# A change to a kernel

A Trainium2 kernel in raw Bass for eight cores. Each change is traced through the code before it is run; then its result is given, and at the end why.

## The inputs

From the reference program:

~~~python
D_MODEL = 1024
BATCH = 1
SEQ = 512
DEPTH = 2
N_MIXERS = 2
HEAD_DIM = 64
N_HEADS = D_MODEL // HEAD_DIM
DILATED_GROUPS = ((128, 1), (512, 4), (2048, 16))
N_GROUPS = len(DILATED_GROUPS)
ROPE_THETA = 500000.0
ROPE_DIM = HEAD_DIM // 4
BLK = 64
CONV_WIDTH = 3
FFN_HIDDEN = -(-8 * D_MODEL // (3 * 256)) * 256
NORM_EPS = 1e-6
NEG_INF = -1e30
kernel_name = "hybrid_dilated_attn_shortconv_adaln_encoder"
_drawn_inputs = setup_inputs
def setup_inputs(seed: int = 0) -> dict:
    key = jax.random.key(seed)
    ks = jax.random.split(key, 16)
    D, F = D_MODEL, FFN_HIDDEN
    n_a = (DEPTH + N_MIXERS - 1) // N_MIXERS
    n_b = DEPTH // N_MIXERS
    nrm = lambda k, shape, fan: jax.random.normal(k, shape, jnp.float32) * (fan ** -0.5)
    return {
        "x": jax.random.normal(ks[0], (BATCH, SEQ, D), jnp.float32),
        "c": jax.random.normal(ks[1], (BATCH, D), jnp.float32),
        "attn_w_qkv": nrm(ks[2], (n_a, D, N_GROUPS * 3 * D), D),
        "attn_w_o": nrm(ks[3], (n_a, D, D), D),
        "conv_w_in": nrm(ks[4], (n_b, D, 3 * D), D),
        "conv_w": nrm(ks[5], (n_b, CONV_WIDTH, D), CONV_WIDTH),
        "conv_w_out": nrm(ks[6], (n_b, D, D), D),
        "ada_w": nrm(ks[7], (DEPTH, D, 6 * D), D),
        "ada_b": 0.02 * jax.random.normal(ks[8], (DEPTH, 6 * D), jnp.float32),
        "norm_mix_g": 1.0 + 0.02 * jax.random.normal(ks[9], (DEPTH, D), jnp.float32),
        "norm_ffn_g": 1.0 + 0.02 * jax.random.normal(ks[10], (DEPTH, D), jnp.float32),
        "ffn_w_in": nrm(ks[11], (DEPTH, D, 2 * F), D),
        "ffn_w_out": nrm(ks[12], (DEPTH, F, D), F),
        "final_g": 1.0 + 0.02 * jax.random.normal(ks[13], (D,), jnp.float32),
    }
def setup_inputs(seed=0):
    import zlib
    import numpy as np
    out = dict(_drawn_inputs(seed))
    spreads = {}
    factors = {'norm_ffn_g': 2.885, 'norm_mix_g': 3.16, 'final_g': 2.779}
    for name, (base, spread) in spreads.items():
        noise = np.random.default_rng([zlib.crc32(name.encode()), seed]).standard_normal(out[name].shape)
        drawn = base * np.exp(spread * noise) if base else spread * noise
        out[name] = __import__('jax').numpy.asarray(drawn.astype(out[name].dtype))
    for name, factor in factors.items():
        out[name] = (out[name] * factor).astype(out[name].dtype)
    return out
~~~

## The kernel

This version passes the check below. Parts that the changes do not touch are left out, as marked.

~~~python
from contextlib import ExitStack
import numpy as np
import concourse.bass as bass
from concourse import mybir
F32 = mybir.dt.float32
F32R = mybir.dt.float32r
ALU = mybir.AluOpType
ACT = mybir.ActivationFunctionType
AXIS = mybir.AxisListType
P = 128
CORES = 8
D = 1024
S = 512
KT = D // P
F = 2816
FT = F // P
DH = 64
HEADS = D // DH
GROUPS = 3
EPS = 1e-6
SCALE = DH ** -0.5
NEG = -1e30
OWN = S // CORES
T = OWN + 2
REACH = 64
DILATION = (1, 4, 16)
GROUP_ORDER = (1, 2, 0)
CLASSES = 4
PER = S // CLASSES
ROWS = P // CLASSES
FROM, NQ = 16, 17
TQ = CLASSES * NQ
W0 = CLASSES * 49
CHUNK0 = W0 // 2
LEFT = CLASSES * FROM + 1
NEAR = W0 // CLASSES
AS = slice(FROM, FROM + NQ)
KLEN = {1: S, 2: S, 0: W0}
KCOL = {1: 0, 2: S, 0: 2 * S}
KEYS = 2 * S + W0
SCOL = {1: 0, 2: PER, 0: 2 * PER}
SCORES = 2 * PER + W0
QUARTERS = 4
QF = D // QUARTERS
SLAB = KT * QF
HALF = D // 2
QHEADS = HEADS // QUARTERS
RING, MORE = 7, 13
HI = 2
ARING = 5
HEAD_SLOTS = (2, 3, 4, 5)
JOBS = 12
FIRST_JOBS = 2
JOB_VEC = (1, 0, 2, 3, 4, 5, 7, 6, 8, 9, 10, 11)
QUERIES = (("Q", 1), ("Q", 2), ("Q", 0))
VALUE_SLABS = (("V", 1), ("V", 2))
QUARTER_SLABS = (*QUERIES, ("K", 0), ("V", 0), ("K", 1), ("K", 2))
QUARTER_SLABS_LAST = (*QUERIES, ("K", 1), ("K", 0), ("K", 2))
TILES = (*(("Q", g, 0) for _, g in QUERIES), ("K", 0, 0), ("K", 0, 1), ("V", 0, 0),
         *(("K", g, part) for g in (1, 2) for part in (0, 1)))
TILES_LAST = (*(("Q", g, 0) for _, g in QUERIES), *(("K", g, part) for part in (0, 1) for g in (1, 0, 2)), ("V", 0, 0))
NT = len(TILES)
def qkv_stream():
    order = []
    for q in range(QUARTERS):
        last = q == QUARTERS - 1
        order += [(what, g, q) for what, g in (QUARTER_SLABS_LAST if last else QUARTER_SLABS)]
        if q:
            order += [(what, g, q - 1) for what, g in VALUE_SLABS]
        if last:
            order += [(what, g, q) for what, g in (("V", 0), *VALUE_SLABS)]
    return order
STREAM = qkv_stream()
SLAB_OF = {slab: n for n, slab in enumerate(STREAM)}
QKV_SLABS = len(STREAM)
ALL_TILES = TILES * (QUARTERS - 1) + TILES_LAST
QKV_TILES = len(ALL_TILES)
WO = QKV_SLABS
PAIRS = FT // 2
FFN_IN0 = WO + QUARTERS
FFN_OUT0 = FFN_IN0 + FT
CONV_IN = FFN_OUT0 + PAIRS
CONV_OUT = CONV_IN + 3 * QUARTERS
FFN_IN1 = CONV_OUT + QUARTERS
FFN_OUT1 = FFN_IN1 + FT
SLABS = FFN_OUT1 + PAIRS
SPLIT_SLABS = (("K", 1), ("K", 2))
SPLITS = [n for n in range(QKV_SLABS) if STREAM[n][:2] in SPLIT_SLABS]
SPLIT_NO = {n: i for i, n in enumerate(SPLITS)}
COLUMN_BANKS = 4
DOWN_BANK = 4
NORM_BANK = 6
SBANK, PTBANK, XBANK, OBANK, QBANK = 2, 4, 5, 7, 7
YBANKS = (4, 5, 6)
SH1, SC1, G1, SH2, SC2, G2 = (KT * n for n in range(6))
L1 = 6 * KT
GATES = (G1, G2, L1 + G1, L1 + G2)
SHIFTS = (SH2, L1 + SH1, L1 + SH2)
SCALES = (SC1, SC2, L1 + SC1, L1 + SC2)
ALL_T, OWN_T = slice(0, T), slice(1, OWN + 1)
COLS = (ALL_T, ALL_T, OWN_T, OWN_T)
GROUPS_OF = (QUARTERS, 2, QUARTERS, 2)
BEFORE = (0, 4, 6, 10)
SLOT_CHUNKS = ((0, 0, 1, 1, 1, 1, 2, 2, 3, 2), *((1, 0, 1, 1, 1, 2, 4, 3, 4, 3),) * 2, (1, 0, 1, 3, 2, 3, 3, 2, 4, 0),
               (0, 3, 3, 0, 2))
CHUNKS = [divmod(c, KT) for c in range(JOBS * KT)]
CHUNK_SLOT = [slot for slot, n in enumerate(sum(SLOT_CHUNKS, ())) for _ in range(n)]
CHUNK_LEAD = 4
HEAD_CHUNKS = FIRST_JOBS * KT
SLAB_0_AFTER = HEAD_CHUNKS - 4
assert len(CHUNK_SLOT) + HEAD_CHUNKS == len(CHUNKS)
def tile_slab(j):
    what, g, _ = ALL_TILES[j]
    return SLAB_OF[what, g, j // NT]
def last_tile(n):
    if n >= QKV_SLABS:
        return QKV_TILES + n - QKV_SLABS + 1
    return max(j for j in range(QKV_TILES) if tile_slab(j) == n) + 1
def chunk_buffers():
    slots, before, uses, last, count = [], [], [], {}, {}
    for c in range(JOBS * KT):
        slot = c % (ARING + 2 * len(HEAD_SLOTS)) if c < HEAD_CHUNKS else (c - HEAD_CHUNKS) % ARING
        slots.append(slot)
        before.append(last.get(slot))
        last[slot] = c
        count[slot] = count.get(slot, 0) + 1
        uses.append(count[slot])
    return slots, before, uses
ADA_SLOT, ADA_BEFORE, ADA_USE = chunk_buffers()
def head_chunks(slot):
    own = [ARING + 2 * HEAD_SLOTS.index(slot) + i for i in range(2)]
    return max(c for c in range(HEAD_CHUNKS) if ADA_SLOT[c] in own) + 1
def mix_steps():
    steps = []
    for q in range(QUARTERS - 1):
        steps += [(q, slice(0, 4), k, slice(2 * rp, 2 * rp + 2)) for k in range(KT) for rp in (0, 1)]
    for heads in (slice(0, 2), slice(2, 4)):
        steps += [(QUARTERS - 1, heads, k, slice(0, CLASSES)) for k in range(KT)]
    return steps
MIXES = mix_steps()
MIXES_TO = [max(i for i, step in enumerate(MIXES) if step[0] == q) + 1 for q in range(QUARTERS)]
def attention_slots():
# ... lines 143 to 145 left out
    for q in range(QUARTERS):
# ... lines 147 to 151 left out
        else:
            s, t, o, mixes = (-3, 0), (-1, -1, 2, 2), 4, ((0, 4), (1, 4), (2, 4), (3, 4))
        for i, slot in enumerate(s):
            at["S"].setdefault(base + slot, []).append(2 * q + i)
        for i, slot in enumerate(t):
            at["T"].setdefault(base + slot, []).append(QHEADS * q + i)
        for slot, n in mixes:
# ... lines 159 to 162 left out
AT = attention_slots()
SLOTS = max(AT["O"]) + 1
def release_time(n):
    if n >= QKV_SLABS:
        return SLOTS + n - QKV_SLABS + 1
    what, g, q = STREAM[n]
    if (what, g) in VALUE_SLABS:
        return min(slot for slot, quarters in AT["O"].items() if q in quarters) + 0.7
    return last_tile(n)
LAST_KEYS = QKV_TILES - 1
MORE_TIMES = (LAST_KEYS,) * 6 + (SLOTS - 1,) * 2 + (SLOTS - 0.3,) * 2 + (SLOTS,) * 3
assert len(MORE_TIMES) == MORE
def raw_buffers():
    free = {k: k - RING for k in range(RING)}
    free |= {RING + i: time for i, time in enumerate(MORE_TIMES)}
    slots, before, uses, times, last = [], [], [], [], {}
    for n in range(SLABS):
        slot = min(free, key=lambda k: (free[k], k))
# ... lines 181 to 187 left out
def hi_buffers():
    slots, before, last = {}, {}, {}
    for i, n in enumerate(SPLITS):
        slot = slots[n] = i % HI
        before[n] = last.get(slot)
        last[slot] = n
    return slots, before
RAW_SLOT, RAW_BEFORE, RAW_USE, RAW_TIME = raw_buffers()
HI_SLOT, HI_BEFORE = hi_buffers()
def chunk_time(c):
    before = ADA_BEFORE[c]
    free = CHUNK_SLOT[before - HEAD_CHUNKS] + 1 if before >= HEAD_CHUNKS else 0
    slot = CHUNK_SLOT[c - HEAD_CHUNKS]
    return max(free, slot - CHUNK_LEAD) - (0.5 if slot >= QKV_TILES else 0)
def chunks_before(n):
    return sum(chunk_time(c) < RAW_TIME[n] for c in range(HEAD_CHUNKS, len(CHUNKS)))
SPLIT_AHEAD = ((4, 6),) * (QUARTERS - 1) + ((1, 3),)
HIGHS_AT = {NT * q + slot: [SPLITS[2 * q + i]] for q in range(QUARTERS) for i, slot in enumerate(SPLIT_AHEAD[q])}
AT["W"] = {QKV_TILES + 1: [WO, WO + 1], QKV_TILES + 2: [WO + 2], QKV_TILES + 3: [WO + 3]}
TURN_QUERIES = len(QUERIES)
def encoder(nc, xT, xown, cb, wstream, adaw, adab, gains, convw, masks, rope, ident, edges, yout):
    with ExitStack() as ctx:
        at = [(nc.sbuf_base + 63) // 64 * 64]
        def sb(name, shape, dt=F32):
            t = nc.alloc_sbuf_tensor_at(name, shape, dt, offset=at[0])
            at[0] += (4 * int(np.prod(shape[1:])) + 63) // 64 * 64
            return t
        def sem(name):
            return ctx.enter_context(nc.semaphore(name))
        ring_at = at[0]
        raw1 = sb("w_raw", [P, RING, SLAB])
        whi1_at = at[0]
        whi1 = sb("w_hi", [P, HI, SLAB], F32R)
# ... lines 221 to 228 left out
        K = sb("keys", [P, 2, KEYS])
        PT = sb("probs_t", [P, CLASSES, 2, QHEADS, NQ])
# ... lines 231 to 253 left out
        gain = sb("gains", [P, 5 * KT])
        aff = sb("mod_gain", [P, 4 * KT])
        cw = sb("conv_w", [P, 3 * KT])
        edge = sb("edges", [P, 2])
        idn = sb("ident", [P, P])
        eps = sb("eps", [P, 1])
        warm = sb("table_load", [1, 8])
        nmax = sb("neg_max", [P, 2])
        turn = sb("turn", [P, 2])
        den = sb("denom", [P, 2])
        rden = sb("denom_inv", [P, 2])
        assert at[0] <= nc.sbuf_usable_end, (at[0], nc.sbuf_usable_end)
        at[0] = ring_at
        wlo1 = sb("w_lo", [P, RING, SLAB], F32R)
        raw2 = []
        for i, a in enumerate((h_at, h_at + 4 * SLAB, h_at + 8 * SLAB, h_at + 12 * SLAB, whi1_at, whi1_at + 4 * SLAB,
                               tok_at, tok_at + 4 * SLAB, y_at, y_at + 4 * SLAB,
                               ada_at, ada_at + 4 * SLAB, ada_at + 8 * SLAB)):
            at[0] = a
            raw2.append(sb(f"w_raw_more{i}", [P, SLAB]))
        assert y_at + 8 * SLAB <= rope_at and ada_at + 12 * SLAB <= y_at
        at[0] = y_at
        xall = sb("x_all", [P, KT, S])
        assert at[0] <= rope_at
        at[0] = tok_at
        sqall = sb("squares_all", [P, KT, S])
        at[0] = k_at
        stdall = sb("rms_all", [P, 2, S])
        assert at[0] <= k_end
        at[0] = rot_at
        x = sb("x_own", [P, KT, T])
        assert at[0] <= rot_end
        at[0] = near_at
        squares = sb("squares", [P, KT, T])
        scaled = sb("x_scaled", [P, KT, T])
        h = sb("h_own", [P, KT, T])
        hid = sb("hidden", [P, FT, T])
        gate = sb("gate", [P, 2, 2, T])
        ctok = sb("conv_c", [P, 2, 2, T])
        cu = sb("conv_cu", [P, 2, 2, T])
        z = sb("conv_z", [P, 2, OWN])
        y_in = sb("conv_y", [P, KT, OWN])
        std = sb("rms", [P, T])
        rstd = sb("rms_inv", [P, T])
        assert at[0] <= ada_at
        ps = ctx.enter_context(nc.psum_tensor("ps", [P, 8, 512], F32))
        flat = ps[:, :, :].rearrange("p b n -> p (b n)")
        raw_in = [sem(f"raw_in{i}") for i in range(RING + MORE)]
        ada_in = [sem(f"ada_in{i}") for i in range(ARING + 2 * len(HEAD_SLOTS))]
        x_in = [sem(f"x_in{i}") for i in range(4)]
        xown_in = sem("xown_in")
        small_in = sem("small_in")
        ident_in = sem("ident_in")
        tables_in = sem("tables_in")
        cond_ready = sem("cond_ready")
        setup = sem("setup")
        zeroed = sem("zeroed")
        mod_ready = sem("mod_ready")
        sqall_ready = sem("sqall_ready")
        ssqall_ready = sem("ssqall_ready")
        stdall_ready = sem("stdall_ready")
        xnall_ready = sem("xnall_ready")
        gain_ready = sem("gain_ready")
        hall_ready = sem("hall_ready")
        hwin_ready = sem("hwin_ready")
        xt_done = sem("xt_done")
        xt_ready = sem("xt_ready")
        hhi_ready = sem("hhi_ready")
        hlo_dve = sem("hlo_dve")
        hi_ready = sem("hi_ready")
        lo_ready = sem("lo_ready")
        tile_done = sem("tile_done")
        qk_read = sem("qk_read")
        qk_ready = sem("qk_ready")
        v_ready = sem("v_ready")
        s_done = sem("s_done")
        s_read = sem("s_read")
        exp_done = sem("exp_done")
        prob_ready = sem("prob_ready")
        pt_done = sem("pt_done")
        pt_ready = sem("pt_ready")
        y_done = sem("y_done")
        y_ready = sem("y_ready")
        pv_done = sem("pv_done")
        o_ready = sem("o_ready")
        link_dve = sem("link_dve")
        gate_ready = sem("gate_ready")
        c_ready = sem("c_ready")
        cu_ready = sem("cu_ready")
        y_made = sem("y_made")
        x_upd = sem("x_upd")
        sq_ready = sem("sq_ready")
        ssq_ready = sem("ssq_ready")
        std_ready = sem("std_ready")
        h_ready = sem("h_ready")
        hid_ready = sem("hid_ready")
        fin_ready = sem("fin_ready")
        out_done = sem("out_done")
        down_half = sem("down_half")
        bank_of, bank_read, rotation, uses = {}, {}, {}, []
        for j, (what, g, part) in enumerate(ALL_TILES):
            q = j // NT
            if what == "Q":
                bank_of[j] = QBANK
            else:
                bank_of[j] = len(uses) % 2
                bank_read[j] = uses[-2] if len(uses) >= 2 else None
            if what == "K" or (what, g) == QUERIES[-1]:
                rotation[j] = len(rotation) + 1
            if what == "K":
                uses.append((qk_read, rotation[j]))
            elif what == "V":
                uses.append((v_ready, q + 1))
        QK_QUARTER = 1 + 2 * GROUPS
        def keys_ready(pair):
            q, half_ = divmod(pair, 2)
            return max(rotation[j] for j in range(q * NT, q * NT + NT) if ALL_TILES[j][::2] == ("K", half_))
        def hi(n, cols):
            return whi1[:, HI_SLOT[n], cols]
        def lo(n, cols):
            return wlo1[:, RAW_SLOT[n], cols]
        def raw(n, cols):
            i = RAW_SLOT[n]
            return raw1[:, i, cols] if i < RING else raw2[i - RING][:, cols]
        def ada(c):
            i = ADA_SLOT[c]
            if i < ARING:
                return aring[:, i, :]
            slot, a = divmod(i - ARING, 2)
            return raw1[:, HEAD_SLOTS[slot], a * D:a * D + D]
        def by_class(t, m):
            return t.rearrange("p (r m) -> p r m", m=m)
        def split(n):
            return n in SPLIT_NO
        def half(i):
            return slice(DH * i, DH * i + DH)
        def group(i, g):
            n = KT // GROUPS_OF[i]
            return range(n * g, n * g + n)
        def column_bank(n, first):
            return (n - first) % COLUMN_BANKS
        ALL = slice(0, SLAB)
        HALVES = (slice(0, SLAB // 2), slice(SLAB // 2, SLAB))
        FREED = ((tile_done, LAST_KEYS),) * 6 + ((y_done, len(MIXES)),) * 2 + ((pv_done, QUARTERS),) * 2 + (
            (mod_ready, JOBS * KT),) * 3
        block = ctx.enter_context(nc.Block())
        @block.sync
        def _(sp):
            def load_slab(n):
                slot = RAW_SLOT[n]
                before = RAW_BEFORE[n]
                if before is not None and (before >= QKV_SLABS or STREAM[before][:2] not in VALUE_SLABS):
                    sp.wait_ge(tile_done, last_tile(before))
                elif before is not None:
                    sp.wait_ge(pv_done, STREAM[before][2] + 1)
                elif slot in HEAD_SLOTS:
                    sp.wait_ge(mod_ready, head_chunks(slot))
                elif slot >= RING:
                    sp.wait_ge(*FREED[slot - RING])
                for c in HALVES:
                    sp.dma_start(raw(n, c), wstream[n][:, c]).then_inc(raw_in[slot], 16)
            def load_chunk(c):
                if ADA_BEFORE[c] is not None:
                    sp.wait_ge(mod_ready, ADA_BEFORE[c] + 1)
                sp.dma_start(ada(c), adaw[CHUNKS[c]]).then_inc(ada_in[ADA_SLOT[c]], 16)
            sp.dma_start(cond[:, :], cb).then_inc(small_in, 16)
            sp.dma_start(bias[:, :], adab).then_inc(small_in, 16)
            sp.dma_start(gain[:, :], gains).then_inc(small_in, 16)
            sp.dma_start(idn[:, :], ident).then_inc(ident_in, 16)
            for i in range(4):
                sp.dma_start(xall[:, 2 * i:2 * i + 2, :], xT[:, 2 * i:2 * i + 2, :]).then_inc(x_in[i], 16)
            for c in range(HEAD_CHUNKS):
                if c == SLAB_0_AFTER:
                    load_slab(0)
                load_chunk(c)
            load_slab(1)
            for dst, src in ((cosT, rope[0]), (sinT, rope[1]), (mask, masks), (cw, convw), (edge, edges)):
                sp.dma_start(dst[:, :], src).then_inc(tables_in, 16)
            c = HEAD_CHUNKS
            for n in range(2, SLABS):
                while c < HEAD_CHUNKS + chunks_before(n):
                    load_chunk(c)
                    c += 1
                load_slab(n)
                if n == WO + 1:
                    sp.wait_ge(qk_ready, QUARTERS * QK_QUARTER)
                    sp.dma_start(x[:, :, :], xown).then_inc(xown_in, 16)
            for i in range(2):
                sp.wait_ge(fin_ready, i + 1)
                sp.dma_start(yout[:, 4 * i:4 * i + 4, :], h[:, 4 * i:4 * i + 4, OWN_T]).then_inc(out_done, 16)
            sp.wait_ge(out_done, 32)
        @block.scalar
        def _(act):
            highs_done = [0]
            def highs(upto):
                for n in range(highs_done[0], upto + 1):
                    highs_done[0] = n + 1
                    if not split(n):
                        continue
                    if HI_BEFORE[n] is not None:
                        act.wait_ge(tile_done, last_tile(HI_BEFORE[n]))
                    act.wait_ge(raw_in[RAW_SLOT[n]], 16 * len(HALVES) * RAW_USE[n])
                    nc.scalar.copy(hi(n, ALL), raw(n, ALL)).then_inc(hi_ready, 1)
            act.wait_ge(small_in, 48)
            nc.scalar.activation(cond[:, :], cond[:, :], ACT.Silu).then_inc(cond_ready, 1)
            for k in range(KT):
                act.wait_ge(x_in[k // 2], 16)
                nc.scalar.activation(sqall[:, k, :], xall[:, k, :], ACT.Square).then_inc(sqall_ready, 1)
            act.wait_ge(setup, 1)
            act.wait_ge(ssqall_ready, 1)
            nc.scalar.activation(stdall[:, 0, :], ps[:, NORM_BANK, :], ACT.Sqrt, bias=eps[:, 0:1],
                                 scale=1.0 / D).then_inc(stdall_ready, 1)
            act.wait_ge(gain_ready, 1)
            for k in range(KT):
                act.wait_ge(xnall_ready, k + 1)
                act.wait_ge(mod_ready, KT + k + 1)
                shift, scale = modv[:, SH1 + k:SH1 + k + 1], aff[:, k:k + 1]
                nc.scalar.activation(by_class(hwin[:, k, :], NEAR), by_class(xall[:, k, :], PER)[:, :, 0:NEAR], ACT.Identity,
                                     bias=shift, scale=scale).then_inc(hwin_ready, 1)
                nc.scalar.activation(hh[:, k, :], xall[:, k, :], ACT.Identity, bias=shift, scale=scale).then_inc(hhi_ready, 1)
            def take_turned(k):
                act.wait_ge(xt_done, k + 1)
                nc.scalar.copy(htok[:, :, k * P:k * P + P],
                               ps[:, XBANK + k % 2, :].rearrange("p (r n) -> p r n", r=CLASSES)).then_inc(xt_ready, 1)
            def take_probs(hd):
                act.wait_ge(s_read, hd + 1)
                b = hd % 2
                nc.scalar.activation(probs[:, b, :], probs[:, b, :], ACT.Exp, bias=nmax[:, b:b + 1], scale=-1.0,
                                     accum_out=den[:, b:b + 1]).then_inc(exp_done, 1)
            def take_pt(hd):
                q, h = divmod(hd, QHEADS)
                act.wait_ge(pt_done, hd + 1)
                if h == 0 and q:
                    act.wait_ge(y_done, MIXES_TO[q - 1])
                    act.wait_ge(pv_done, q)
                bank = PTBANK + h % 2
                far = ps[:, bank, 0:2 * P].rearrange("p (g r n) -> p r g n", g=2, r=CLASSES)
                near = ps[0:CHUNK0, bank, 2 * P:4 * P].rearrange("p (c r n) -> p c r n", c=2, r=CLASSES)
                nc.scalar.copy(PT[:, :, :, h, :], far[:, :, :, 0:NQ]).then_inc(pt_ready, 1)
                nc.scalar.copy(PT0[:, h, :, :].rearrange("p c (r a) -> p c r a", r=CLASSES),
                               near[:, :, :, 0:NQ]).then_inc(pt_ready, 1)
            def take_mixed(i):
                q, heads, k, classes = MIXES[i]
                act.wait_ge(y_done, i + 1)
                if q:
                    act.wait_ge(pv_done, q)
                r, n = classes.stop - classes.start, heads.stop - heads.start
                src = ps[:, YBANKS[i % 3], 0:2 * r * n * NQ]
                dst = mixed[:, k, classes, :, :]
# ... lines 503 to 508 left out
            def take_o(q):
                act.wait_ge(pv_done, q + 1)
                nc.scalar.copy(o_all[:, 2 * q:2 * q + 2, :].rearrange("p i (a r) -> p i r a", r=CLASSES),
                               ps[:, OBANK, 0:2 * TQ].rearrange("p (i r a) -> p i r a", i=2, r=CLASSES)).then_inc(o_ready, 1)
            for j in range(SLOTS):
# ... lines 514 to 530 left out
                if j < QKV_TILES and ALL_TILES[j][0] == "V":
                    q = j // NT
                    act.wait_ge(tile_done, j + 1)
                    if q >= 2:
                        act.wait_ge(pv_done, q - 1)
                    nc.scalar.copy(V0[:, q % 2, :, :],
                                   ps[0:CHUNK0, bank_of[j], :].rearrange("p (a n) -> p a n", a=2)).then_inc(v_ready, 1)
            warmed = [0]
            def load_table(function):
                nc.scalar.activation(warm[:, warmed[0]:warmed[0] + 1], eps[0:1, 0:1], function)
                warmed[0] += 1
            def square(i):
                for g in range(GROUPS_OF[i]):
                    act.wait_ge(x_upd, BEFORE[i] + g + 1)
                    ks = slice(group(i, g).start, group(i, g).stop)
                    nc.scalar.activation(squares[:, ks, COLS[i]], x[:, ks, COLS[i]], ACT.Square).then_inc(sq_ready, 1)
                act.wait_ge(ssq_ready, i + 1)
                nc.scalar.activation(std[:, COLS[i]], ps[:, NORM_BANK, COLS[i]], ACT.Sqrt, bias=eps[:, 0:1],
                                     scale=1.0 / D).then_inc(std_ready, 1)
            def gates(layer, first):
                for i in range(PAIRS):
                    n, c = first + 2 * i, layer * PAIRS + i
                    act.wait_ge(tile_done, last_tile(n))
                    if c >= 2:
                        act.wait_ge(hid_ready, c - 1)
                    cols = COLS[1 + 2 * layer]
                    m = cols.stop - cols.start
                    nc.scalar.activation(gate[:, c % 2, :, cols],
                                         ps[:, column_bank(n, first), 0:2 * m].rearrange("p (a m) -> p a m", a=2),
                                         ACT.Silu).then_inc(gate_ready, 1)
            load_table(ACT.Sqrt)
            square(0)
            load_table(ACT.Silu)
            gates(0, FFN_IN0)
            load_table(ACT.Sqrt)
            square(1)
            for i in range(QUARTERS):
                n = CONV_IN + 3 * i
                act.wait_ge(tile_done, last_tile(n))
                if i >= 2:
                    act.wait_ge(cu_ready, i - 1)
                nc.scalar.copy(ctok[:, i % 2, :, :], ps[:, column_bank(n, CONV_IN), 0:2 * T].rearrange(
                    "p (a m) -> p a m", a=2)).then_inc(c_ready, 1)
# ... lines 574 to 579 left out
        def _(dve):
            links, lows_done = [0], [0]
            def link(ins):
                links[0] += 1
                ins.then_inc(link_dve, 1)
                dve.wait_ge(link_dve, links[0])
            def lows(upto):
                for n in range(lows_done[0], upto + 1):
                    lows_done[0] = n + 1
                    if not split(n):
                        continue
                    dve.wait_ge(hi_ready, SPLIT_NO[n] + 1)
                    nc.vector.tensor_tensor(lo(n, ALL), raw(n, ALL), hi(n, ALL).bitcast(F32),
                                            ALU.subtract).then_inc(lo_ready, 1)
            def chunk(c):
                job, k = CHUNKS[c]
                dve.wait_ge(ada_in[ADA_SLOT[c]], 16 * ADA_USE[c])
                m = KT * JOB_VEC[job] + k
                nc.vector.tensor_tensor_reduce(ada(c), ada(c), cond[:, :], 1.0, bias[:, m:m + 1], ALU.mult, ALU.add,
                                               modv[:, m:m + 1]).then_inc(mod_ready, 1)
            def mod_gain(i, vec):
                g = slice(KT * i, KT * i + KT)
                dve.wait_ge(mod_ready, KT * JOB_VEC.index(vec // KT) + KT)
                nc.vector.scalar_tensor_tensor(out=aff[:, g], in0=modv[:, vec:vec + KT], scalar=1.0, in1=gain[:, g],
                                               op0=ALU.add, op1=ALU.mult).then_inc(gain_ready, 1)
                dve.wait_ge(gain_ready, i + 1)
# ... lines 606 to 630 left out
            def rotate(j):
                count = rotation[j]
                what, g, part = ALL_TILES[j]
                dve.wait_ge(tile_done, j + 1)
                n = KLEN[g] if what == "K" else 2 * GROUPS * TQ
# ... lines 636 to 642 left out
                else:
                    to = K[:, part, KCOL[g]:KCOL[g] + n]
                    if not g:
                        src2, a2, b2 = (by_class(t, NEAR) for t in (src, a, b))
# ... lines 647 to 653 left out
            def masked(hd):
                b = hd % 2
                dve.wait_ge(s_done, hd // 2 + 1)
                if hd >= 2:
                    dve.wait_ge(pt_done, hd - 1)
                nc.vector.memset(turn[:, b:b + 1], 0.0)
                nc.vector.tensor_tensor_reduce(probs[:, b, :], ps[:, SBANK + b, 0:SCORES], mask[:, :], -SCALE, 3e38,
                                               ALU.add, ALU.min, nmax[:, b:b + 1]).then_inc(s_read, 1)
            def normalise(hd):
                b = hd % 2
                dve.wait_ge(exp_done, hd + 1)
                link(nc.vector.reciprocal(rden[:, b:b + 1], den[:, b:b + 1]))
                nc.vector.tensor_scalar(probs[:, b, :], probs[:, b, :], rden[:, b:b + 1], None,
                                        ALU.mult).then_inc(prob_ready, 1)
            dve.wait_ge(tables_in, 5 * 16)
            for j in range(SLOTS):
                chunks = [HEAD_CHUNKS + i for i, slot in enumerate(CHUNK_SLOT) if slot == j]
                for pair in AT["S"].get(j, ()):
                    masked(2 * pair)
# ... lines 673 to 687 left out
            def by_k(t, first, k, m):
                return t[:, first + k.start:first + k.stop].unsqueeze(2).broadcast_to([P, k.stop - k.start, m])
            def residual(i, g, bank):
                cols = COLS[i]
                m = cols.stop - cols.start
                for c, k in enumerate(group(i, g)):
                    last = nc.vector.scalar_tensor_tensor(out=x[:, k, cols], in0=ps[:, bank, c * m:c * m + m],
                                                          scalar=modv[:, GATES[i] + k:GATES[i] + k + 1],
                                                          in1=x[:, k, cols], op0=ALU.mult, op1=ALU.add)
                last.then_inc(x_upd, 1)
# ... lines 698 to 716 left out
            def gated(layer, first):
                cols = COLS[1 + 2 * layer]
                m = cols.stop - cols.start
                for i in range(PAIRS):
                    n, c = first + 2 * i + 1, layer * PAIRS + i
                    dve.wait_ge(tile_done, last_tile(n))
                    dve.wait_ge(gate_ready, c + 1)
                    nc.vector.tensor_tensor(hid[:, 2 * i:2 * i + 2, cols], gate[:, c % 2, :, cols],
                                            ps[:, column_bank(n, first), 0:2 * m].rearrange("p (a m) -> p a m", a=2),
                                            ALU.mult).then_inc(hid_ready, 1)
            def down(i, n):
                for g in range(2):
                    if g:
                        dve.wait_ge(tile_done, last_tile(n))
                    else:
                        dve.wait_ge(down_half, i // 2 + 1)
                    residual(i, g, DOWN_BANK + g)
            mod_gain(1, SC2)
            mod_gain(2, L1 + SC1)
            mod_gain(3, L1 + SC2)
            dve.wait_ge(xown_in, 16)
            for g in range(QUARTERS):
                dve.wait_ge(tile_done, last_tile(WO + g))
                residual(0, g, column_bank(WO + g, WO))
            norm(0)
            gated(0, FFN_IN0)
            down(1, CONV_IN - 1)
            norm(1)
            for i in range(QUARTERS):
                n, b = CONV_IN + 3 * i, i % 2
                dve.wait_ge(tile_done, last_tile(n + 1))
                dve.wait_ge(c_ready, i + 1)
                nc.vector.tensor_tensor(cu[:, b, :, :], ctok[:, b, :, :], ps[:, column_bank(n + 1, CONV_IN), 0:2 * T].rearrange(
                    "p (a m) -> p a m", a=2), ALU.mult).then_inc(cu_ready, 1)
                dve.wait_ge(cu_ready, i + 1)
                ends = cu[:, b, :, 0:T:T - 1]
                link(nc.vector.tensor_tensor(ends, ends, edge[:, :].unsqueeze(1).broadcast_to([P, 2, 2]), ALU.mult))
                for w in range(3):
                    for a in (0, 1):
                        tap = cw[:, 3 * (2 * i + a) + w:3 * (2 * i + a) + w + 1]
                        src = cu[:, b, a, w:w + OWN]
                        if w == 0:
                            ins = nc.vector.tensor_scalar(z[:, a, :], src, tap, None, ALU.mult)
                        else:
                            ins = nc.vector.scalar_tensor_tensor(out=z[:, a, :], in0=src, scalar=tap, in1=z[:, a, :],
                                                                 op0=ALU.mult, op1=ALU.add)
                    link(ins)
                dve.wait_ge(tile_done, last_tile(n + 2))
                nc.vector.tensor_tensor(y_in[:, 2 * i:2 * i + 2, :], z[:, :, :],
                                        ps[:, column_bank(n + 2, CONV_IN), 0:2 * OWN].rearrange("p (a m) -> p a m", a=2),
                                        ALU.mult).then_inc(y_made, 1)
            for g in range(QUARTERS):
                dve.wait_ge(tile_done, last_tile(CONV_OUT + g))
                residual(2, g, column_bank(CONV_OUT + g, CONV_OUT))
            norm(2)
            gated(1, FFN_IN1)
            down(3, SLABS - 1)
            norm(3)
        @block.tensor
        def _(pe):
            def weights(n):
                if split(n):
                    pe.wait_ge(lo_ready, SPLIT_NO[n] + 1)
                else:
                    pe.wait_ge(raw_in[RAW_SLOT[n]], 16 * len(HALVES) * RAW_USE[n])
            def turn_tokens(k):
                pe.wait_ge(hall_ready, k + 1)
                if k >= 2:
                    pe.wait_ge(xt_ready, k - 1)
                for r in range(CLASSES):
                    last = nc.tensor.transpose(ps[:, XBANK + k % 2, r * P:r * P + P], xall[:, k, r * P:r * P + P],
                                               idn[:, :])
                last.then_inc(xt_done, 1)
            def scores(pair):
                q, part = divmod(pair, 2)
                pe.wait_ge(qk_ready, keys_ready(pair))
                pe.wait_ge(zeroed, 1)
                if pair:
                    pe.wait_ge(s_read, 2 * pair)
                for i, g in enumerate(GROUP_ORDER):
                    n = PER if g else W0
                    for r in range(CLASSES):
                        key = KCOL[g] + (r * PER if g else 0)
                        for b in (0, 1):
                            last = nc.tensor.matmul(ps[r * ROWS:r * ROWS + NQ, SBANK + b, SCOL[g]:SCOL[g] + n],
                                                    queries[half(b), 2 * i + part, r * NQ:r * NQ + NQ],
                                                    K[half(b), part, key:key + n], start=True, stop=True)
                last.then_inc(s_done, 1)
            def mixed_before(hd):
                at = min(slot for slot, heads in AT["T"].items() if hd in heads)
                return sum(len(steps) for slot, steps in AT["Y"].items() if slot < at)
            def transpose(hd):
                b = hd % 2
                pe.wait_ge(prob_ready, hd + 1)
                if hd >= 2:
                    pe.wait_ge(pt_ready, 2 * (hd - 1))
                if mixed_before(hd):
                    pe.wait_ge(y_ready, mixed_before(hd))
                for i in range(4):
                    n, col = (P, i * P) if i < 2 else (CHUNK0, 2 * P + (i - 2) * CHUNK0)
                    last = nc.tensor.transpose(ps[0:n, PTBANK + b, i * P:i * P + P], probs[:, b, col:col + n], idn[:, :])
                last.then_inc(pt_done, 1)
            def mix(i):
                q, heads, k, classes = MIXES[i]
                pe.wait_ge(pt_ready, 2 * (QHEADS * q + heads.stop))
                if i >= 3:
                    pe.wait_ge(y_ready, i - 2)
                n = 2 * (heads.stop - heads.start) * NQ
                for r in range(classes.start, classes.stop):
                    c = (r - classes.start) * n
                    to = slice(c, c + n)
                    probs_of = PT[:, r, :, heads, :].rearrange("p g h n -> p g (h n)")
                    if n < P:
                        for b in (0, 1):
                            w = slice(k * P + b * DH, k * P + b * DH + DH)
                            last = nc.tensor.matmul(ps[half(b), YBANKS[i % 3], to], htok[:, r, w], probs_of,
                                                    start=True, stop=True)
                    else:
# ... lines 835 to 837 left out
            def values(q):
                pe.wait_ge(y_ready, MIXES_TO[q])
                pe.wait_ge(v_ready, q + 1)
                for pair in (0, 1):
                    for g in (1, 2):
                        n = SLAB_OF["V", g, q]
                        weights(n)
                        for k in range(KT):
                            for b in (0, 1):
                                h = 2 * pair + b
                                w = slice(k * QF + h * DH, k * QF + h * DH + DH)
                                nc.tensor.matmul(ps[half(b), OBANK, pair * TQ:pair * TQ + TQ], raw(n, w),
                                                 mixed[:, k, :, (g - 1) * QHEADS + h, :],
                                                 start=(g == 1 and k == 0), stop=False)
                    for c in (0, 1):
                        for b in (0, 1):
                            h = 2 * pair + b
                            last = nc.tensor.matmul(ps[half(b), OBANK, pair * TQ:pair * TQ + TQ],
                                                    V0[:, q % 2, c, h * DH:h * DH + DH], PT0[:, h, c, :],
                                                    start=False, stop=(c == 1))
                last.then_inc(pv_done, 1)
            def three(out_, a_hi, a_lo, b_hi, b_lo, first, stop):
                nc.tensor.matmul(out_, a_hi, b_hi, start=first, stop=False)
                nc.tensor.matmul(out_, a_lo, b_hi, start=False, stop=False)
                return nc.tensor.matmul(out_, a_hi, b_lo, start=False, stop=stop)
            def tile(j):
                what, g, part = ALL_TILES[j]
                q, n, bank = j // NT, tile_slab(j), bank_of[j]
                if (what, g) == QUERIES[0] and q:
                    pe.wait_ge(qk_read, rotation[(q - 1) * NT + len(QUERIES) - 1])
                    if q >= 2:
                        pe.wait_ge(o_ready, q - 1)
                if what != "Q" and bank_read[j] is not None:
                    pe.wait_ge(*bank_read[j])
                weights(n)
                if what == "Q":
                    for pair in (0, 1):
                        i = 2 * GROUP_ORDER.index(g) + pair
                        for k in range(KT):
                            if j == 0:
                                pe.wait_ge(hwin_ready, k + 1)
                            for b in (0, 1):
                                w = slice(k * QF + pair * P + b * DH, k * QF + pair * P + b * DH + DH)
                                last = nc.tensor.matmul(ps[half(b), bank, i * TQ:i * TQ + TQ], raw(n, w),
                                                        by_class(hwin[:, k, :], NEAR)[:, :, AS], start=(k == 0), stop=(k == KT - 1))
                elif what == "V":
                    for a in (0, 1):
                        for k in range(KT):
                            w = slice(k * QF, k * QF + QF)
                            t = slice(a * CHUNK0, a * CHUNK0 + CHUNK0)
                            last = nc.tensor.matmul(ps[0:CHUNK0, bank, a * QF:a * QF + QF], hwin[:, k, t], raw(n, w),
                                                    start=(k == 0), stop=(k == KT - 1))
                else:
                    for k in range(KT):
                        w = slice(k * QF + part * P, k * QF + part * P + P)
                        if g:
                            if j < NT:
                                pe.wait_ge(hlo_dve, k + 1)
                            last = three(ps[:, bank, :], hi(n, w), lo(n, w), hh[:, k, :], hl[:, k, :],
                                         k == 0, k == KT - 1)
                        else:
                            last = nc.tensor.matmul(ps[:, bank, 0:W0], raw(n, w), hwin[:, k, :], start=(k == 0),
                                                    stop=(k == KT - 1))
                last.then_inc(tile_done, 1)
            def clear(bank, n):
                for b in (0, 1):
                    nc.tensor.matmul(ps[half(b), bank, 0:n], zeros[:, :], cosT[:, 0:n], start=True, stop=False)
            def output(n, ks):
                bank = column_bank(n, WO)
                weights(n)
                if ks.start == 0:
                    clear(bank, 2 * T)
                for blk in (0, 1):
                    for k in ks:
                        for b in (0, 1):
                            w = slice(k * QF + blk * P + b * DH, k * QF + blk * P + b * DH + DH)
                            last = nc.tensor.matmul(ps[half(b), bank, blk * T:blk * T + T], raw(n, w), o_all[:, k, ALL_T],
                                                    start=False, stop=(blk == 1 and k == KT - 1))
                return last
            pe.wait_ge(setup, 1)
            for k in range(KT):
                pe.wait_ge(sqall_ready, k + 1)
                for b in (0, 1):
                    last = nc.tensor.matmul(ps[half(b), NORM_BANK, :], ones[:, :], sqall[:, k, :], start=(k == 0),
                                            stop=(k == KT - 1))
            last.then_inc(ssqall_ready, 1)
            pe.wait_ge(ident_in, 16)
            for j in range(SLOTS):
                for q in AT["O"].get(j, ()):
# ... lines 927 to 931 left out
                for n in AT["W"].get(j, ()):
                    if n - WO < 2:
                        pe.wait_ge(*uses[n - WO - 2])
                    pe.wait_ge(o_ready, QUARTERS - 1)
                    output(n, range(KT - 2))
                for i in AT["Y"].get(j, ()):
# ... lines 938 to 942 left out
            def column(n, src, cols, bank, ready=None, per=1, read=None):
                weights(n)
                if read is not None:
                    pe.wait_ge(*read)
                m = cols.stop - cols.start
                for blk in (0, 1):
                    for k in range(KT):
                        if blk == 0 and ready is not None and k % per == 0:
                            pe.wait_ge(ready[0], ready[1] + k // per + 1)
                        for b in (0, 1):
                            w = slice(k * QF + blk * P + b * DH, k * QF + blk * P + b * DH + DH)
                            last = nc.tensor.matmul(ps[half(b), bank, blk * m:blk * m + m], raw(n, w), src[:, k, cols],
                                                    start=(k == 0), stop=(k == KT - 1))
                last.then_inc(tile_done, 1)
            def square_sums(i, g):
                pe.wait_ge(sq_ready, BEFORE[i] + g + 1)
                for k in group(i, g):
                    for b in (0, 1):
                        last = nc.tensor.matmul(ps[half(b), NORM_BANK, COLS[i]], ones[:, :], squares[:, k, COLS[i]],
                                                start=(k == 0), stop=(k == KT - 1))
                if g == GROUPS_OF[i] - 1:
                    last.then_inc(ssq_ready, 1)
            def ffn(layer, first, out):
# ... lines 966 to 975 left out
                for t in range(PAIRS):
                    n = out + t
                    weights(n)
                    pe.wait_ge(hid_ready, layer * PAIRS + t + 1)
                    for blk in range(KT):
                        bank, c = DOWN_BANK + blk // 4, (blk % 4) * m
                        for a in (0, 1):
                            k = 2 * t + a
                            for b in (0, 1):
                                w = slice(a * D + blk * P + b * DH, a * D + blk * P + b * DH + DH)
                                last = nc.tensor.matmul(ps[half(b), bank, c:c + m], raw(n, w), hid[:, k, cols],
                                                        start=False, stop=(k == FT - 1 and blk % 4 == 3))
                        if t == PAIRS - 1 and blk == 3:
# ... lines 989 to 992 left out
            for i in range(QUARTERS):
                pe.wait_ge(o_ready, QUARTERS)
                output(WO + i, range(KT - 2, KT)).then_inc(tile_done, 1)
            for g in range(QUARTERS):
                square_sums(0, g)
            ffn(0, FFN_IN0, FFN_OUT0)
            def conv_read(j):
                if j < COLUMN_BANKS:
                    return None
                before, its = divmod(j - COLUMN_BANKS, 3)
                return (c_ready, cu_ready, y_made)[its], before + 1
            for j in range(3 * QUARTERS):
                i, part = divmod(j, 3)
                column(CONV_IN + j, h, OWN_T if part == 2 else ALL_T, column_bank(CONV_IN + j, CONV_IN),
                       (h_ready, 2) if j == 0 else None, 4, conv_read(j))
            for i in range(QUARTERS):
# ... lines 1009 to 1014 left out
def core_tokens(core):
    return (OWN * core - LEFT + np.arange(S)) % S
def core_constants(core):
# ... lines 1018 to 1021 left out
    for r in range(CLASSES):
        for a in range(NQ):
# ... lines 1024 to 1026 left out
            for g in range(GROUPS):
                kt = by_class[r] if g else near
                seen = ((qt - kt) % DILATION[g] == 0) & (np.abs(qt - kt) <= REACH * DILATION[g])
                row[SCOL[g]:SCOL[g] + len(kt)] = np.where(seen, 0, NEG)
    half = DH // 8
    inv = np.float32(500000.0) ** (-np.arange(half, dtype=np.float32) * np.float32(2.0 / (DH // 4)))
    ang = (by_class.reshape(-1).astype(np.float32)[None, :] * inv[:, None]).astype(np.float32)
    rope = np.zeros((2, P, S), np.float32)
    rope[0] = 1
    for head in (0, DH):
        for part, sign in ((0, -1), (half, 1)):
            rope[0, head + part:head + part + half] = np.cos(ang)
            rope[1, head + part:head + part + half] = sign * np.sin(ang)
    edges = np.ones((P, 2), np.float32)
    edges[:, 0] = core != 0
    edges[:, 1] = core != CORES - 1
    return masks.reshape(P, SCORES), rope, edges
def column_slabs(w):
    n = w.shape[1] // QF
    return w.reshape(KT, P, n, QF).transpose(2, 1, 0, 3).reshape(n, P, SLAB)
# ... lines 1047 to 1052 left out
    def ffn(w_in, w_out):
        g, u = column_slabs(w_in[:, :F]), column_slabs(w_in[:, F:])
        out.append(np.stack([g, u], axis=1).reshape(FT, P, SLAB))
        out.append(w_out.reshape(PAIRS, 2, P, D).transpose(0, 2, 1, 3).reshape(PAIRS, P, SLAB))
# ... lines 1057 to 1064 left out
def feature_major(v):
    return np.ascontiguousarray(v.reshape(-1, P).T)
def kernel(x, c, attn_w_qkv, attn_w_o, conv_w_in, conv_w, conv_w_out, ada_w, ada_b, norm_mix_g, norm_ffn_g,
# ... lines 1068 to 1074 left out
    shared = {
        "cb": np.broadcast_to(a["c"][0], (P, D)),
        "wstream": weight_stream(a["attn_w_qkv"][0], a["attn_w_o"][0], a["ffn_w_in"], a["ffn_w_out"],
                                 a["conv_w_in"][0], a["conv_w_out"][0]),
        "adaw": vecs[list(JOB_VEC)],
# ... lines 1080 to 1095 left out
    args = [nc.dram_tensor(k, v.shape, mybir.dt.from_np(v.dtype), kind="ExternalInput").ap()
            for k, v in maps[0].items()]
    args.append(nc.dram_tensor("y", (P, KT, OWN), F32, kind="ExternalOutput").ap())
# ... lines 1099 to 1102 left out
~~~

## The check

Each version is built for the chip and then run in the instruction-level simulator with its race detector on. The run must end, and the outputs must be finite and agree with the reference within bounds. A version can fail by a data race, a semaphore race, a deadlock, NaN or inf, wrong values, a read of memory that it has not written, or a refusal by the build. The simulator fills memory that was never written with NaN and refuses most reads of bytes that still belong to an earlier tile. The race detector takes semaphore waits and drains, with what follows from them, as order. Queue order serves between TensorE's matmuls and transposes, except in the row-tile case below; on another engine it does not order a compute instruction's write after an earlier compute instruction's read, whatever the distance. It also counts as data races, when nothing orders them, two engines on one PSUM bank and 32-partition quadrant, reads included; two matmuls from different row tiles of one tiling mode into one bank and quadrant; and two Pool instructions in which different Q7 cores both read or both write the same 16 partitions, the cores being counted from each operand's start partition. A wait on an engine's compute instruction covers its earlier compute instructions. Most reads of SBUF or PSUM bytes last written under another tensor's name are refused, padding included.

## Change 1, to the kernel above

~~~diff
--- before.py
+++ after.py
@@ -393,6 +393,7 @@
         def column_bank(n, first):
             return (n - first) % COLUMN_BANKS
         ALL = slice(0, SLAB)
+        IN_FLIGHT, PACED_FROM = 3, FFN_IN0
         HALVES = (slice(0, SLAB // 2), slice(SLAB // 2, SLAB))
         FREED = ((tile_done, LAST_KEYS),) * 6 + ((y_done, len(MIXES)),) * 2 + ((pv_done, QUARTERS),) * 2 + (
             (mod_ready, JOBS * KT),) * 3
@@ -410,7 +411,10 @@
                     sp.wait_ge(mod_ready, head_chunks(slot))
                 elif slot >= RING:
                     sp.wait_ge(*FREED[slot - RING])
-                for c in HALVES:
+                for i, c in enumerate(HALVES):
+                    if n >= PACED_FROM:
+                        m, part = divmod(2 * n + i - IN_FLIGHT, 2)
+                        sp.wait_ge(raw_in[RAW_SLOT[m]], 32 * (RAW_USE[m] - 1) + 16 * (part + 1))
                     sp.dma_start(raw(n, c), wstream[n][:, c]).then_inc(raw_in[slot], 16)
             def load_chunk(c):
                 if ADA_BEFORE[c] is not None:
~~~

### Trace

1. Hunk 1 adds the Python constants `IN_FLIGHT, PACED_FROM = 3, FFN_IN0`. Hunk 2 changes the load loop in `load_slab` to `for i, c in enumerate(HALVES)`. For `n >= PACED_FROM` it computes `m, part = divmod(2 * n + i - IN_FLIGHT, 2)` and adds an SP wait on `raw_in[RAW_SLOT[m]]` before each half's DMA. No buffer, bank, shape or increment changes.

2. Numbers. The first three quarters of `qkv_stream` give 7 slabs each, 21. The last gives 6, making 27. Value slabs for q = 1, 2, 3 add 6, and the tail adds 3: `QKV_SLABS` = 36. So WO = 36, FFN_IN0 = 40, FFN_OUT0 = 62, CONV_IN = 73, CONV_OUT = 85, FFN_IN1 = 89, FFN_OUT1 = 111 and SLABS = 122. Pacing covers slabs 40 to 121.

3. Indices, first trip. n = 40, i = 0: 80 - 3 = 77, so m = 38, part = 1, threshold 32*(U-1)+32 = 32*U, where U = `RAW_USE[38]`. n = 40, i = 1: 78, so m = 39, part = 0, threshold 32*(U-1)+16. Middle, n = 80: (78, 1), then (79, 0). Last, n = 121: (119, 1), then (120, 0). All m are at least 38 and already loaded by this same SP stream, so no index leaves the tables. The inner names `i`, `m`, `part` are local to `load_slab`, and no outer loop is disturbed.

4. Can SP stall for ever? Each wait names DMAs that SP issued earlier: slab n-2 or n-1. Each slab adds 2*16 = 32 to its slot's semaphore, and `RAW_USE` counts uses, which agrees with `16 * len(HALVES) * RAW_USE[n]` in `weights`. A transfer needs nothing from a later SP instruction once issued. The thresholds are reachable, and a DMA in flight completes without consumers. No cycle arises from these waits. The body of `raw_buffers` is partly left out, so exact slots are unknown, but this argument does not need them.

5. Do the part = 1 waits have a unique meaning? At n = 40, i = 0, `raw_in` of slab 38 must reach 32*U. Only the two halves of slab 38 and all earlier uses of that slot can give that total, and all of them are needed. Every increment issued so far on that semaphore is required, so this wait is well defined.

6. Does the part = 0 wait mean "half 0 of slab n-1 has landed"? The SP order is: DMA 39 half 0 (+16 on slot(39)), DMA 39 half 1 (+16 on the same semaphore), the waits of slab 40, DMA 40 half 0, then the wait slot(39) >= 32*(U-1)+16. Both halves of slab 39 have been issued by then. Slab 39 is below PACED_FROM, so nothing in its loop orders half 1 behind half 0.

7. Do later, paced slabs order them? For n = 41, i = 1 the wait concerns slab 40. Half 1 of slab 40 was issued after a wait for (39, 0), not for (40, 0). Half 0 of slab 41 then waited for (39, 1). No step in between waits for half 0 of slab 40 before its half 1 starts. Both increments are therefore open when SP waits for +16, and the same holds for n = 80 and n = 121.

8. Could queue order on SP settle it? The Trainium skill's page on DMA bandwidth and descriptors says completion is not FIFO per issuing engine, and that with two DMAs in flight on one semaphore a wait for the first count can be met by the second DMA's early engine completions. Half 1, or a mixture of both, can thus satisfy a threshold meant for half 0. Other printed DMA waits take whole totals: 48 on `small_in`, 80 on `tables_in`, 32 on `out_done`, 32 per use on `raw_in`.

9. Does a consumer wait rescue it? `weights(n)` on PE waits for the full 32 per use, so data reads stay correct and no value changes. The buffer-reuse wait `sp.wait_ge(tile_done, last_tile(before))` concerns the slot's former slab, and nothing makes it cover slab n-1. Thus the data paths are intact and only the semaphore wait is ambiguous.

10. Weighing. No deadlock, space problem, wrong value or data race follows. The partial wait at n = 40, i = 1 is the first point where either of two unordered increments can meet the threshold, and it recurs for every paced slab. The forecast is a semaphore race on `raw_in`.

Verdict before the run: it fails with a semaphore race (chance of passing: 7 in 100).

### Result

The version failed with a semaphore race.

~~~text
SemaphoreRace: SP (I-426) waits for semaphore $103 raw_in3 >= 176, which can be met by SP (I-420) (incremented it to 176) and also by SP (I-421) (incremented it to 192): on hardware the wait may pass after either.
~~~

## Trying a fix

Step 6 found it: `raw_in3` >= 176 is 32*5+16, a sixth use's part = 0 wait at I-426, and I-420 and I-421 are that slab's two unordered halves, reaching 176 and 192. The wait must take the whole slab's 192, which needs both.

~~~diff
--- before.py
+++ after.py
@@ -414,6 +414,6 @@
                 for i, c in enumerate(HALVES):
                     if n >= PACED_FROM:
-                        m, part = divmod(2 * n + i - IN_FLIGHT, 2)
-                        sp.wait_ge(raw_in[RAW_SLOT[m]], 32 * (RAW_USE[m] - 1) + 16 * (part + 1))
+                        m = (2 * n + i - IN_FLIGHT) // 2
+                        sp.wait_ge(raw_in[RAW_SLOT[m]], 16 * len(HALVES) * RAW_USE[m])
                     sp.dma_start(raw(n, c), wstream[n][:, c]).then_inc(raw_in[slot], 16)
             def load_chunk(c):
~~~

Each pacing wait now takes every increment issued so far on its semaphore, so no half can stand in for the other. Half 0 waits for slab n-2 and half 1 for slab n-1, both fully issued, so SP cannot block itself. At most 3 halves stay in flight, only 2 after a half 1. No semaphore, buffer or space is added. The remaining risk is a second fault hidden by the first, which the intact `tile_done` and `weights` waits make unlikely. Chance of passing: 95 in 100.

The patched version passed the check.

The run confirms that whole-slab pacing waits clear the race; the patched version was not run on a chip. The fault is gone, but with more order than needed: half 1 of slab n now also waits for half 1 of slab n-1, giving up that overlap. "At most 3 halves stay in flight" holds only once half 0 of slab 40 is issued: before the first pacing wait all four halves of slabs 38 and 39 may be in flight. No other printed wait needs mending.

## Why change 1 failed

The deciding rule is in the message, and the Trainium skill's DMA page supports it: DMAs in flight complete in no fixed order, and an early completion can fill the count meant for another. Before the change, `weights` and `highs` took only whole totals of 32 per use, for which both halves are needed, so the order of the two did not matter.

On a chip the wait can pass early too, but it only limits transfers in flight. Data readers waited for 32 per use and slot reuse for `tile_done` or the like, so by the code only the pacing would slip, not the values (not run).

The trace in hindsight. Steps 6 to 8 decided it, and they hold. Recounted: 36 QKV slabs, FFN_IN0 = 40, SLABS = 122, and 2*40 + 1 - 3 = 78 gives m = 39, part 0, as stated. The results settle that the partial wait is reported and that whole totals in its place pass. Which slab the message blames depends on left-out lines of `raw_buffers`. Step 10 places the first such wait at n = 40. The message does not name the slab, but the adjacent numbers I-420 and I-421 fit slab 39, whose halves have no pacing wait between them. Step 9's claim that values stay correct is from the code and was not run for the failing version; the patched version passed the comparison of values.

To carry over. When a new wait asks for a count between the increments of two DMAs that share a semaphore, check whether both can be in flight at that wait; if so, the partial count does not say which one landed.
